# A change to a kernel

A Trainium2 kernel in raw Bass. Each change is traced through the code before it is run; then its result is given, and at the end why.

## The inputs

From the reference program:

~~~python
D_MODEL = 1024
BATCH = 1
SEQ = 512
DEPTH = 1
CONV_CH = D_MODEL
CONV_WIDTH = 31
HEAD_DIM = 64
N_Q_HEADS = D_MODEL // HEAD_DIM
N_KV_HEADS = N_Q_HEADS // 8
GROUP = N_Q_HEADS // N_KV_HEADS
WINDOW = 128
ROT_DIM = HEAD_DIM // 4
ROPE_THETA = 500000.0
W_CONV_COLS = 2 * CONV_CH
W_Q_COLS = N_Q_HEADS * HEAD_DIM
W_KV_COLS = N_KV_HEADS * HEAD_DIM
W_GATE_COLS = 2 * D_MODEL
IN_COLS = W_CONV_COLS + W_Q_COLS + 2 * W_KV_COLS + W_GATE_COLS
N_EXPERTS = 32
TOP_K = 4
D_EXPERT = D_MODEL
SWIGLU_LIMIT = 7.0
SWIGLU_ALPHA = 1.702
EXPERT_BLOCK = 128
RMS_EPS = 1e-5
LN_EPS = 1e-5
kernel_name = "hybrid_conformer_swa_sink_moe_block"
F32 = jnp.float32
_drawn_inputs = setup_inputs
def setup_inputs(seed: int = 0) -> dict:
    key = jax.random.key(seed)
    ks = jax.random.split(key, 20)
    L, D, C, E, F = DEPTH, D_MODEL, CONV_CH, N_EXPERTS, D_EXPERT
    nrm = lambda k, shape, fan: jax.random.normal(k, shape, F32) * (fan ** -0.5)
    x = jax.random.normal(ks[0], (BATCH, SEQ, D), F32)
    positions = jnp.broadcast_to(jnp.arange(SEQ, dtype=jnp.int32), (BATCH, SEQ))
    return {
        "x": x,
        "positions": positions,
        "g_mix_norm": 1.0 + 0.02 * jax.random.normal(ks[1], (L, D), F32),
        "w_in": nrm(ks[2], (L, D, IN_COLS), D),
        "w_dw": nrm(ks[3], (L, CONV_WIDTH, C), CONV_WIDTH),
        "b_dw": 0.01 * jax.random.normal(ks[4], (L, C), F32),
        "g_conv_ln": 1.0 + 0.02 * jax.random.normal(ks[5], (L, C), F32),
        "b_conv_ln": 0.01 * jax.random.normal(ks[6], (L, C), F32),
        "w_conv_out": nrm(ks[7], (L, C, D), C),
        "attn_sinks": 0.5 * jax.random.normal(ks[8], (L, N_Q_HEADS), F32),
        "w_attn_out": nrm(ks[9], (L, N_Q_HEADS * HEAD_DIM, D), N_Q_HEADS * HEAD_DIM),
        "w_out": nrm(ks[10], (L, D, D), D),
        "g_ffn_norm": 1.0 + 0.02 * jax.random.normal(ks[11], (L, D), F32),
        "w_router": nrm(ks[12], (L, D, E), D),
        "b_router": 0.01 * jax.random.normal(ks[13], (L, E), F32),
        "w_mlp1": nrm(ks[14], (L, E, D, 2 * F), D),
        "b_mlp1": 0.01 * jax.random.normal(ks[15], (L, E, 2 * F), F32),
        "w_mlp2": nrm(ks[16], (L, E, F, D), F),
        "b_mlp2": 0.01 * jax.random.normal(ks[17], (L, E, D), F32),
        "g_final": 1.0 + 0.02 * jax.random.normal(ks[18], (D,), F32),
    }
def setup_inputs(seed=0):
    import zlib
    import numpy as np
    out = dict(_drawn_inputs(seed))
    spreads = {}
    factors = {'b_conv_ln': 2.803, 'attn_sinks': 5.901, 'b_mlp1': 8.0, 'b_mlp2': 8.0, 'g_final': 2.906}
    for name, (base, spread) in spreads.items():
        noise = np.random.default_rng([zlib.crc32(name.encode()), seed]).standard_normal(out[name].shape)
        drawn = base * np.exp(spread * noise) if base else spread * noise
        out[name] = __import__('jax').numpy.asarray(drawn.astype(out[name].dtype))
    for name, factor in factors.items():
        out[name] = (out[name] * factor).astype(out[name].dtype)
    return out
~~~

## The kernel

This version passes the check below. Parts that the changes do not touch are left out, as marked.

~~~python
from contextlib import ExitStack
import numpy as np
import concourse.bass as bass
from concourse import mybir
F32 = mybir.dt.float32
F32R = mybir.dt.float32r
BF16 = mybir.dt.bfloat16
I32 = mybir.dt.int32
ALU = mybir.AluOpType
ACT = mybir.ActivationFunctionType
AX = mybir.AxisListType
P = 128
D = 1024
SEQ = 512
TT = SEQ // P
KB = D // P
TAPS = 31
# ... lines 18 to 25 left out
SCALE = HD ** -0.5
EPS = 1e-5
E = 32
TOPK = 4
CAP = 96
G = 32
NG = CAP // G
K_EACH = 4
PAIRS = KB // 2
FC = 256
# ... lines 36 to 39 left out
LIST = 3
# ... lines 41 to 53 left out
K_ID, K_MEAN, K_ONE, K_ROT, K_MASK = 0, 128, 256, 384, 512
K_FREQ = K_MASK + 512
K_HALFPI = K_FREQ + 1
K_P = K_HALFPI + 1
K_E = K_P + 1
K_TILE = K_E + E
K_SEG = K_TILE + TT
K_W = K_SEG + P
B_TRI, B_ONE, B_SLOT = 0, 128, 256
HOT = NG * P + CAP
PLACE = (0, 2 * G, G)
B_TOK = B_SLOT + HOT
B_W = B_TOK + TT * 3
V_DW, V_BDW, V_GLN, V_BLN, V_GMIX, V_BR = 0, 248, 256, 264, 272, 280
# ... lines 68 to 79 left out
NOWHERE = 1024.0
ROWS = SEQ * TOPK
# ... lines 82 to 84 left out
class Chain:
    def __init__(self, eng, sem):
        self.eng, self.sem, self.n = eng, sem, 0
    def add(self, ins):
        ins.then_inc(self.sem, 1)
        self.n += 1
    def sync(self, back=0, base=0):
        self.eng.wait_ge(self.sem, base + self.n - back)
    def link(self, ins, base=0):
        self.add(ins)
        self.sync(0, base)
def at(ap3, i):
    return ap3[:, bass.ds(i, 1), :].rearrange("p a n -> p (a n)")
def flat(x):
    return x[:, :, :].rearrange("p a n -> p (a n)")
def halves(ap, n):
    return ap.rearrange("p (a n) -> p a n", n=n)
# ... lines 102 to 108 stand in the diff
def heads_of(ap, u):
    hp, blk = (u // 8) * 4 + (u % 2) * 2, (u // 2) % 4
    return ap[:, hp:hp + 2, blk * WIN:(blk + 1) * WIN]
def dense_half(nc, t):
    bank = t.bank
    ident = t.kf[:, K_ID:K_ID + P]
    eps = t.eps[:, 0:1]
    with nc.Block() as block:
        @block.sync
        def _(sp):
            for q in range(4):
                sp.dma_start(t.xT[:, 2 * q:2 * q + 2, :], t.d_xT[:, 2 * q:2 * q + 2, :]).then_inc(t.s_xT[q], 16)
                if q == 0:
                    sp.dma_start(t.kf[:, :], t.d_kf).then_inc(t.s_kf, 16)
            for s in range(NSLOT):
                sp.dma_start(t.wring[:, s, :], t.d_dense[s]).then_inc(t.s_w[s], 16)
            with sp.Fori(1, C_KV // NSLOT) as r:
                for s in range(NSLOT):
                    sp.wait_ge(t.s_prod, (r - 1) * NSLOT + s + 1)
                    sp.dma_start(t.wring[:, s, :], t.d_dense[bass.ds(r * NSLOT + s, 1)].rearrange("a p n -> (a p) n")).then_inc(t.s_w[s], 16)
# ... lines 129 to 133 left out
            with sp.Fori(C_GATE // NSLOT + 1, N_CHUNK // NSLOT) as r:
                for s in range(NSLOT):
                    sp.wait_ge(t.s_prod, (r - 1) * NSLOT + s - 1)
                    sp.dma_start(t.wring[:, s, :], t.d_dense[bass.ds(r * NSLOT + s, 1)].rearrange("a p n -> (a p) n")).then_inc(t.s_w[s], 16)
# ... lines 138 to 151 left out
        def _(pool):
# ... lines 153 to 155 left out
            def weight_rest(slot, hi, count):
                pool.wait_ge(t.s_whi, count)
                pool.tensor_tensor(t.wlo[:, slot, :], t.wring[:, slot, :], hi.bitcast(F32), ALU.subtract).then_inc(t.s_wlo, 1)
            def rest(x, hi, lo, k, count):
                pool.wait_ge(t.s_hi, count)
                pool.tensor_tensor(lo[:, k, :], x[:, k, :], hi[:, k, :].bitcast(F32), ALU.subtract).then_inc(t.s_lo, 1)
# ... lines 162 to 202 left out
            for k in range(KB):
                n = C_AOUT + 2 + k
                weight_rest(n % NSLOT, upper(t, n), used(n))
# ... lines 206 to 211 stand in the diff
            act.dma_start(t.chan[:, :], t.d_chan).then_inc(t.s_const, 16)
            act.dma_start(t.pos_i[:, :], t.d_pos.partition_broadcast(P)).then_inc(t.s_const, 16)
            act.dma_start(t.sinks[:, :], t.d_sinks.partition_broadcast(P)).then_inc(t.s_const, 16)
            act.dma_start(t.wr[:, :], t.d_wr).then_inc(t.s_const, 16)
            def weight_upper(slot, hi, loaded):
                act.wait_ge(t.s_w[slot], loaded)
                act.activation(hi, t.wring[:, slot, :], ACT.Copy).then_inc(t.s_whi, 1)
# ... lines 219 to 226 left out
            act.activation(t.rstd[:, :], bank[7][:, :], ACT.Sqrt, bias=eps).then_inc(t.s_root, 1)
            for k in range(KB):
                act.wait_ge(t.s_uT, k + 1)
                act.activation(t.u_hi[:, k, :], t.uT[:, k, :], ACT.Copy).then_inc(t.s_hi, 1)
            act.wait_ge(t.s_ang, 2)
            act.activation(t.sin[:, :], t.ang[:, :], ACT.Sin).then_inc(t.s_rope, 1)
            act.activation(t.cos[:, :], t.cos[:, :], ACT.Sin, bias=t.kf[:, K_HALFPI:K_HALFPI + 1], scale=-1.0).then_inc(t.s_rope, 1)
            def taps(i, part):
                for x in range(2 * part, 2 * part + 2):
# ... lines 236 to 240 left out
                    act.activation(t.xcos[:, x % 2, :] if x else t.odd[:, :], t.cT[:, i, k:k + SEQ], ACT.Copy,
                                   scale=t.chan[:, V_DW + i * TAPS + k:V_DW + i * TAPS + k + 1]).then_inc(t.s_tapped, 1)
            for n in range(C_KV):
                act.wait_ge(t.s_prod, n + 1)
                source = bank[n % NSLOT][:, :]
                if n >= C_Q:
                    act.activation(t.qT[:, n - C_Q, :], source, ACT.Copy).then_inc(t.s_evac, 1)
                elif n % 2 == 0:
                    act.activation(t.cT[:, n // 2, HALO:CW], source, ACT.Copy).then_inc(t.s_evac, 1)
# ... lines 250 to 254 left out
            for n in (C_KV, C_KV + 1):
# ... lines 256 to 261 left out
                else:
                    act.activation(t.vT[:, :], bank[n % NSLOT][:, :], ACT.Copy).then_inc(t.s_evac, 1)
# ... lines 264 to 267 left out
            def exponentials(u):
                act.wait_ge(t.s_max, u + 1)
                for x in range(4):
                    act.activation(t.sm[:, u % 2, x, :], t.sm[:, u % 2, x, :], ACT.Exp, bias=t.negm[:, u, x:x + 1],
                                   scale=SCALE, accum_out=t.rsum[:, u, x:x + 1]).then_inc(t.s_exp, 1)
                act.activation(t.esink[:, u, :], t.esink[:, u, :], ACT.Exp).then_inc(t.s_exp, 1)
            def upper_rows(ks):
                for k in ks:
                    act.wait_ge(t.s_ln, k + 1)
                    act.activation(t.cv_hi[:, k, :], t.cv[:, k, :], ACT.Copy).then_inc(t.s_hi, 1)
            for n in range(C_GATE, C_COUT):
                i = n - C_GATE
                if i == I_VAR:
                    act.wait_ge(t.s_stat, 3)
                    act.activation(t.rstd[:, :], bank[7][:, :], ACT.Sqrt, bias=eps).then_inc(t.s_root, 1)
# ... lines 283 to 296 left out
                if i == 0:
                    act.wait_ge(t.s_vt, 1)
                    act.activation(t.v[:, 1:, :], halves(bank[4][:, :], P), ACT.Copy).then_inc(t.s_v, 1)
# ... lines 300 to 302 left out
                for k in range(4 * (i - I_VAR), 4 * (i - I_VAR) + 4) if i in (I_VAR, I_VAR + 1) else ():
                    act.wait_ge(t.s_lnt, k + 1)
                    act.activation(t.xT[:, k, :], t.cv[:, k, :], ACT.Sigmoid, bias=t.chan[:, V_BLN + k:V_BLN + k + 1],
                                   scale=t.chan[:, V_GLN + k:V_GLN + k + 1]).then_inc(t.s_lns, 1)
                    act.wait_ge(t.s_lns, k + 1)
                    act.activation(t.cv[:, k, :], t.cv[:, k, :], ACT.Identity, bias=t.chan[:, V_BLN + k:V_BLN + k + 1],
                                   scale=t.chan[:, V_GLN + k:V_GLN + k + 1]).then_inc(t.s_lna, 1)
# ... lines 310 to 312 left out
            for u in range(NU):
# ... lines 314 to 316 left out
                act.activation(t.pT[:, 0, :, :], halves(bank[4][:, :], P), ACT.Copy).then_inc(t.s_ept0, 1)
                act.wait_ge(t.s_pv, u + 1)
                act.activation(heads_of(t.o_hi, u), halves(bank[6][:, 0:2 * WIN], WIN), ACT.Copy).then_inc(t.s_eo, 1)
# ... lines 320 to 331 left out
            act.dma_start(t.gffn[:, :], t.d_gffn.partition_broadcast(P)).then_inc(t.s_late, 16)
            act.dma_start(t.b2[:, :], t.d_b2).then_inc(t.s_late, 16)
            act.dma_start(t.b1all[:, :], t.d_b1).then_inc(t.s_late, 16)
            for n in range(C_AOUT + 2, N_CHUNK):
# ... lines 336 to 338 left out
                if k < KB:
                    act.wait_ge(t.s_merge, KB + k + 1)
                    act.activation(t.mix_hi[:, k, :], t.mix[:, k, :], ACT.Copy).then_inc(t.s_hi, 1)
            act.activation(t.nv1[:, 0:1], t.eps[:, 0:1], ACT.Sqrt).then_inc(t.s_root, 1)
            for j in range(TT):
# ... lines 344 to 348 left out
                act.activation(t.ss[:, j:j + 1], t.ss[:, j:j + 1], ACT.Sqrt, bias=eps, scale=1.0 / D).then_inc(t.s_root, 1)
            for j in range(TT):
                act.wait_ge(t.s_ut, 2 * j + 1)
                act.activation(t.u2T[:, 0:4, j * P:(j + 1) * P], halves(bank[2 * (j % 2)][:, :], P), ACT.Copy).then_inc(t.s_eut0, 1)
# ... lines 353 to 358 stand in the diff
                for i, (a, b) in enumerate(((lhs_hi, rhs_hi), (lhs_lo, rhs_hi), (lhs_hi, rhs_lo))):
                    mm = pe.matmul(out, a, b, start=start and i == 0, stop=stop and i == 2)
# ... lines 361 to 369 left out
            def scores(u):
# ... lines 371 to 377 left out
                for x in range(2):
                    for half in range(2):
                        rows = slice(half * HD, half * HD + HD)
                        mm = pe.matmul(bank[2 * (u % 2) + half][:, x * 2 * WIN:(x + 1) * 2 * WIN], t.qT[rows, hp + x, blk * WIN:(blk + 1) * WIN],
# ... lines 382 to 397 left out
            for n in range(C_GATE, C_COUT):
                s, i = n % NSLOT, n - C_GATE
                if i == I_MEAN:
                    pe.wait_ge(t.s_csum, KB - 1)
                    pe.matmul(bank[6][:, :], t.kf[:, K_MEAN:K_MEAN + P], t.csum[:, 0, :], start=True, stop=True).then_inc(t.s_stat, 1)
                if i == I_VAR:
                    pe.wait_ge(t.s_csum, 2 * (KB - 1))
                    pe.matmul(bank[7][:, :], t.kf[:, K_MEAN:K_MEAN + P], t.csum[:, 1, :], start=True, stop=True).then_inc(t.s_stat, 1)
# ... lines 406 to 420 left out
                if i >= I_MEAN:
                    for j in range(2 * (i - I_MEAN), min(2 * (i - I_MEAN) + 2, KB + KV)):
# ... lines 423 to 426 left out
                        pe.matmul(bank[4 + j % 2][:, :], t.kf[:, K_ROT:K_ROT + P], rotated(t, j), start=True, stop=True).then_inc(t.s_swap, 1)
# ... lines 428 to 482 left out
            for j in range(TT):
# ... lines 484 to 489 left out
                for c in range(2):
                    for x in range(4):
                        k = 4 * c + x
                        mm = pe.transpose(bank[2 * (j % 2) + c][:, x * P:(x + 1) * P], t.u2[:, j, k * P:(k + 1) * P], ident)
# ... lines 494 to 496 left out
            for k in range(KB):
                for j in range(TT):
                    mm = pe.matmul(bank[4][E * j:E * (j + 1), 0:P], t.wr[:, k * E:(k + 1) * E], t.u2T[:, k, j * P:(j + 1) * P],
                                   start=(k == 0), stop=(k == KB - 1))
            mm.then_inc(t.s_route, 1)
            pe.wait_ge(t.s_lt, 1)
            pe.transpose(bank[5][:, 0:P], t.lT[:, :], ident).then_inc(t.s_route, 1)
            pe.wait_ge(t.s_sel, 1)
            selb = t.selb[:, :, :]
            pe.matmul(halves(bank[6][:, 0:TT * E], E), t.kb[:, B_TRI:B_TRI + P], selb, start=True, stop=False)
            for j in range(TT - 1):
                for i in range(j + 1, TT):
                    mm = pe.matmul(bank[6][:, i * E:(i + 1) * E], t.kb[:, B_ONE:B_ONE + P], t.selb[:, j, :], start=False, stop=(j == TT - 2))
            mm.then_inc(t.s_route, 1)
            for j in range(TT):
                mm = pe.matmul(bank[7][:, 0:E], t.kb[:, B_ONE:B_ONE + P], t.selb[:, j, :], start=(j == 0), stop=(j == TT - 1))
# ... lines 513 to 528 stand in the diff
            dve.memset(t.eps[:, :], EPS).then_inc(t.s_eps, 1)
            for k in range(1, KB, 2):
                dve.wait_ge(t.s_xT[k // 2], 16)
# ... lines 532 to 535 left out
            step.link(dve.reciprocal(t.rstd[:, :], t.rstd[:, :]))
            for k in range(KB):
                dve.scalar_tensor_tensor(t.uT[:, k, :], t.xT[:, k, :], t.chan[:, V_GMIX + k:V_GMIX + k + 1], t.rstd[:, :],
                                         ALU.mult, ALU.mult).then_inc(t.s_uT, 1)
            step.link(dve.tensor_copy(t.kb[:, :], t.kb32[:, :]))
            step.link(dve.tensor_copy(t.ang[:, :], t.pos_i[:, :]))
            step.link(dve.tensor_scalar(t.ang[:, :], t.ang[:, :], t.kf[:, K_FREQ:K_FREQ + 1], None, ALU.mult))
            step.link(dve.tensor_scalar(t.cos[:, :], t.ang[:, :], 1.0 / TWO_PI, ROUND, ALU.mult, ALU.add))
            step.link(dve.tensor_scalar(t.cos[:, :], t.cos[:, :], ROUND, None, ALU.subtract))
            for part in (PI_A, PI_B, PI_C):
                step.link(dve.scalar_tensor_tensor(t.ang[:, :], t.cos[:, :], -part, t.ang[:, :], ALU.mult, ALU.add))
# ... lines 547 to 551 left out
            with dve.Fori(0, KB) as i:
                conv = Chain(dve, t.s_tap)
# ... lines 554 to 573 left out
                dve.sem_inc(t.s_gated, 1)
            dve.wait_ge(t.s_stat, 2)
            for k in range(KB):
                dve.tensor_tensor(t.cv[:, k, :], t.cv[:, k, :], bank[6][:, :], ALU.subtract).then_inc(t.s_cent, 1)
            dve.wait_ge(t.s_rope, 2)
            dve.wait_ge(t.s_evac, C_KV + 1)
            for i in range(KB + KV):
# ... lines 581 to 586 left out
                if i == 2 * (I_VAR - I_MEAN) - 1:
# ... lines 588 to 590 left out
                    for k in range(KB):
                        dve.tensor_tensor(t.cv[:, k, :], t.cv[:, k, :], t.rstd[:, :], ALU.mult).then_inc(t.s_lnt, 1)
# ... lines 593 to 609 left out
            def output_rest(u):
                dve.wait_ge(t.s_eo, u + 1)
                dve.tensor_tensor(heads_of(t.o_lo, u), halves(bank[6][:, 0:2 * WIN], WIN), heads_of(t.o_hi, u).bitcast(F32), ALU.subtract).then_inc(t.s_olo, 1)
            def gate_conv(k):
                dve.wait_ge(t.s_prod, used(C_COUT + k))
                dve.tensor_tensor(t.mix[:, k, :], bank[7][:, :], t.gates[:, k, :], ALU.mult).then_inc(t.s_merge, 1)
            def probabilities(u):
# ... lines 617 to 622 left out
                dve.sem_inc(t.s_prob, 1)
# ... lines 624 to 631 left out
            for u in range(NU):
# ... lines 633 to 635 left out
                dve.tensor_copy(t.pT[:, 1, :, :], halves(bank[5][:, :], P)).then_inc(t.s_ept1, 1)
# ... lines 637 to 645 left out
            for k in range(KB):
                dve.wait_ge(t.s_prod, used(C_AOUT + k))
# ... lines 648 to 653 stand in the diff
                    dve.wait_ge(t.s_rows, j + 1)
                else:
                    dve.wait_ge(t.s_prod, used(N_CHUNK - 1))
                for c in range(2):
                    dve.tensor_tensor(t.h[:, j, c * SEQ:(c + 1) * SEQ], t.h[:, j, c * SEQ:(c + 1) * SEQ], bank[2 * j + c][:, :], ALU.add).then_inc(t.s_h, 1)
# ... lines 659 to 662 left out
            dve.wait_ge(t.s_late, 48)
# ... lines 664 to 673 left out
            dve.wait_ge(t.s_route, 1)
            dve.tensor_scalar(t.lT[:, :], bank[4][:, 0:P], t.chan[:, V_BR:V_BR + 1], None, ALU.add).then_inc(t.s_lt, 1)
            dve.wait_ge(t.s_route, 2)
            step.link(dve.tensor_copy(t.logits[:, :, :], halves(bank[5][:, 0:P], E)))
# ... lines 678 to 680 left out
            dve.tensor_scalar(t.nv1[:, :].unsqueeze(2), t.top[:, :, 0:1], -1.0, None, ALU.mult).then_inc(t.s_top, 1)
            v4 = t.top[:, :, TOPK - 1:TOPK].to_broadcast([P, TT, E])
            step.add(dve.tensor_tensor(t.sel[:, :, :], t.logits[:, :, :], v4, ALU.is_gt))
            step.link(dve.tensor_tensor(t.tie[:, :, :], t.logits[:, :, :], v4, ALU.is_equal))
            step.link(dve.tensor_reduce(t.room[:, :], t.sel[:, :, :], AX.X, ALU.add))
            step.link(dve.tensor_scalar(t.room[:, :], t.room[:, :], -1.0, float(TOPK), ALU.mult, ALU.add))
            def running(out, x):
                step.link(dve.tensor_tensor_scan(flat(out), t.kf[:, K_SEG:K_SEG + P], flat(x), 0.0, ALU.mult, ALU.add))
            running(t.rank, t.tie)
            step.link(dve.tensor_tensor(t.rank[:, :, :], t.rank[:, :, :], t.room[:, :].unsqueeze(2).to_broadcast([P, TT, E]), ALU.is_le))
# ... lines 691 to 693 left out
            dve.wait_ge(t.s_gexp, TT)
            step.link(dve.tensor_tensor(t.gate[:, :, :], t.gexp[:, :, :], t.sel[:, :, :], ALU.mult))
# ... lines 696 to 704 stand in the diff
            step.link(dve.tensor_scalar(t.tie[:, :, :], t.place[:, :, :], float(CAP), None, ALU.is_lt))
            step.link(dve.tensor_tensor(t.sel[:, :, :], t.sel[:, :, :], t.tie[:, :, :], ALU.subtract))
            running(t.rank, t.tie)
            running(t.late, t.sel)
            step.link(dve.tensor_tensor(t.late[:, :, :], t.late[:, :, :], t.rank[:, :, E - 1:E].to_broadcast([P, TT, E]), ALU.add))
# ... lines 710 to 769 stand in the diff
            with sp.Fori(1, n) as i:
                e = expert_of(sp, i)
                for q in range(PAIRS):
                    sp.wait_ge(t.s_w1used, i * PAIRS + (q + 1 - PAIRS))
                    sp.dma_start(t.w1[:, 2 * q:2 * q + 2, :], t.d_w1[bass.ds(e, 1), q].rearrange("e p a n -> (e p) a n")).then_inc(t.s_w1[q], 16)
                for q in range(2):
                    sp.wait_ge(t.s_w2used, i * 2 + (q - 1))
                    sp.dma_start(t.w2[:, 2 * q:2 * q + 2, :, :],
                                 t.d_w2[bass.ds(e, 1), q].rearrange("e p j a n -> (e p) j a n")).then_inc(t.s_w2[q], 16)
# ... lines 779 to 788 left out
                sp.wait_ge(t.s_res, j + 1)
                sp.dma_start(t.out[j * P:(j + 1) * P, :], t.u2[:, j, :]).then_inc(t.s_out, 16)
# ... lines 791 to 797 stand in the diff
            pool.memset(t.xg[:, :], 0.0).then_inc(t.s_blank, 1)
# ... lines 799 to 807 stand in the diff
                pool.sem_inc(t.s_go, 1)
                gather()
                pool.wait_ge(t.s_ysb, i * NG + NG + 1)
                pool.wait_ge(t.s_sidx, i + 1)
                pool.sem_inc(t.s_go, 1)
                pool.indirect_dma_start(out=t.d_y, out_offset=bass.IndirectOffsetOnAxis(ap=t.sidx[:, 0:1], axis=0), in_=t.ysb[:, :],
                                        in_offset=None, bounds_check=ROWS - 1, oob_is_err=False).then_inc(t.s_scat, 16)
            pool.wait_ge(t.s_gather, n * 16 + 32)
# ... lines 816 to 826 stand in the diff
                for half in range(2):
                    act.activation(t.b1[:, half * FC:(half + 1) * FC], bank[PY[half]][:, FC:], ACT.Copy).then_inc(t.s_b1, 1)
                for g in range(NG):
                    act.wait_ge(t.s_glu, i * NG + g + 1)
                    act.activation(t.sig[:, g, :], t.hb[:, g, 0:FC], ACT.Sigmoid, scale=ALPHA).then_inc(t.s_sig, 1)
                    if g == 1:
                        turn(i + 1)
                act.wait_ge(t.s_scat, i * 16)
                for g in range(NG):
# ... lines 836 to 839 left out
                    for c in range(4):
                        token = slice(c * G, (c + 1) * G)
                        out = act.activation(t.ysb[PLACE[g]:PLACE[g] + G, c * FC:(c + 1) * FC], bank[PY[g % 2]][token, 0:FC], ACT.Copy,
                                             scale=t.sgate[token, bass.ds(i * NG + g, 1)])
                    out.then_inc(t.s_ysb, 1)
            act.activation(t.nv1[:, 0:1], t.eps[:, 0:1], ACT.Sqrt).then_inc(t.s_froot, 1)
            for j in range(TT):
                act.wait_ge(t.s_sum, (TOPK - 1) * TT + j + 1)
                act.activation(t.u2[:, j, :], t.h[:, j, :], ACT.Square, accum_out=t.ss[:, j:j + 1]).then_inc(t.s_fss, 1)
                act.wait_ge(t.s_fss, j + 1)
# ... lines 850 to 858 stand in the diff
                        pe.matmul(bank[5][:, 4 * g:4 * g + 3], t.hot[:, j, g * P:(g + 1) * P], t.bring[:, j, bass.ds(e, 1), 3:6].rearrange("p a n -> p (a n)"),
                                  start=(j == 0), stop=(j == TT - 1))
                for j in range(TT):
                    mm = pe.matmul(bank[5][0:CAP, 32:39], t.hot[:, j, NG * P:], t.bring[:, j, bass.ds(e, 1), 0:7].rearrange("p a n -> p (a n)"),
                                   start=(j == 0), stop=(j == TT - 1), tile_position=(0, 0))
                mm.then_inc(t.s_disp, 1)
            def spread_bias(i):
                pe.wait_ge(t.s_pick, i + 1)
                for half in range(2):
                    mm = pe.matmul(bank[PY[half]][:, FC:], t.pick[:, :], t.b1all[:, half * FC:(half + 1) * FC], start=True, stop=True)
                mm.then_inc(t.s_spread, 1)
            def turn(i):
                pe.wait_ge(t.s_gather, i * 16 + 16)
                for c in range(2):
                    for x in range(4):
                        k = 4 * c + x
                        mm = pe.transpose(bank[PX[c]][:, x * CAP:(x + 1) * CAP], t.xg[0:CAP, k * P:(k + 1) * P], ident[0:CAP, 0:CAP])
                    mm.then_inc(t.s_xt, 1)
            def up(k, g):
                for c in range(4):
                    cols = t.w1[:, k, :].rearrange("p (a n) -> p a n", a=2)[:, :, c * FC:(c + 1) * FC]
                    mm = pe.matmul(halves(bank[g][c * G:(c + 1) * G, :], FC), t.xe[:, k, PLACE[g]:PLACE[g] + G], cols,
                                   start=(k == 0), stop=(k == KB - 1), tile_position=(0, c * G))
                return mm
            def after(sem):
                pe.matmul(bank[5][0:G, 2 * P:2 * P + 1], ident[:, 0:G], ident[:, 0:1], start=True, stop=True).then_inc(sem, 1)
# ... lines 885 to 909 left out
            def work(i, groups):
                last = groups - 1
                for k in range(K_EACH):
# ... lines 913 to 918 left out
                    if k == 1:
                        pe.wait_ge(t.s_slots, i + 3)
                        dispatch(i + 2)
# ... lines 922 to 939 left out
                turn(i + 1)
                down(i, 0, last)
                down(i, 1, last)
                if groups == NG:
# ... lines 944 to 959 stand in the diff
                pe.wait_ge(t.s_ae, i * NG + 1)
                tokens = pe.value_load(t.lists[0:1, bass.ds(i + 2 * P, 1)], min_val=0, max_val=SEQ)
                with pe.If(tokens > (NG - 1) * G):
                    work(i, NG)
                with pe.Else():
# ... lines 965 to 978 stand in the diff
                chain.sync(0, base)
                ins.then_inc(t.s_hot, 1)
            def slots(i, chain, base):
                dve.wait_ge(t.s_disp, i + 1)
                chain.add(dve.tensor_copy(t.slot[:, :, :], bank[5][:, 0:12].rearrange("p (a n) -> p a n", n=4)[:, :, 0:3]))
                dve.tensor_copy(t.rowf[:, 0:7], bank[5][0:CAP, 32:39]).then_inc(t.s_slots, 1)
                chain.sync(0, base)
                dve.wait_ge(t.s_slots, i + 2)
                if not isinstance(i, int) or i:
                    dve.wait_ge(t.s_gather, i * 16)
                row, spare = t.rowf[:, 7:8], t.rowf[:, 8:9]
                chain.add(dve.tensor_tensor(row, t.rowf[:, 0:1], t.rowf[:, 1:2], ALU.add))
                chain.link(dve.tensor_scalar(spare, t.rowf[:, 2:3], -SKIPPED, SKIPPED, ALU.mult, ALU.add), base)
                dve.scalar_tensor_tensor(t.gidx[0:CAP, :], row, 0.25, spare, ALU.mult, ALU.add).then_inc(t.s_gidx, 1)
                chain.add(dve.tensor_tensor(spare, spare, t.rowf[:, 6:7], ALU.add))
                chain.link(dve.tensor_tensor(t.slot[:, :, 0], t.slot[:, :, 0], t.slot[:, :, 1], ALU.add), base)
# ... lines 995 to 1001 stand in the diff
                dve.tensor_copy(t.xe[:, 4:8, :], halves(bank[PX[1]][:, 0:4 * CAP], CAP)).then_inc(t.s_xe, 1)
            def gated(i, g, chain, base):
# ... lines 1004 to 1011 left out
                dve.tensor_scalar(t.hb[:, g, 0:FC], t.hb[:, g, 0:FC], LIMIT, None, ALU.min).then_inc(t.s_glu, 1)
                chain.link(dve.tensor_scalar(t.hb[:, g, FC:], t.hb[:, g, FC:], LIMIT, -LIMIT, ALU.min, ALU.max), base)
                dve.wait_ge(t.s_glu, i * NG + g + 1)
                chain.link(dve.scalar_tensor_tensor(t.a[:, g, :], t.hb[:, g, FC:], 1.0, t.hb[:, g, 0:FC], ALU.add, ALU.mult), base)
# ... lines 1016 to 1018 left out
            def turned(i, g):
                dve.wait_ge(t.s_at, i * NG + g + 1)
# ... lines 1021 to 1036 stand in the diff
            with dve.Fori(0, n) as i:
                step, base = Chain(dve, t.s_step), i * STEPS
                find(i + 2, step, base)
                slots(i + 2, step, base)
                dve.wait_ge(t.s_spread, i + 1)
                dve.sem_inc(t.s_passed, 1)
                pick(i + 1)
                dve.wait_ge(t.s_scat, i * 16)
                dve.tensor_copy(t.sidx[:, :], t.srow[:, bass.ds(i, 1)]).then_inc(t.s_sidx, 1)
                for g in range(NG):
                    gated(i, g, step, base)
                    swiglu(i, g)
                    if g == 1:
                        turn(i + 1)
                    turned(i, g)
                assert step.n == STEPS, step.n
            for r in range(TOPK - 1):
                dve.wait_ge(t.s_early[r], 16)
                for j in range(TT):
                    if r:
                        dve.wait_ge(t.s_sum, (r - 1) * TT + j + 1)
                    dve.tensor_tensor(t.h[:, j, :], t.h[:, j, :], t.early[r][:, j, :], ALU.add).then_inc(t.s_sum, 1)
# ... lines 1059 to 1073 left out
def build(nc, io):
    with ExitStack() as ctx:
# ... lines 1076 to 1098 left out
        def sem(name):
            return ctx.enter_context(nc.semaphore(name))
# ... lines 1101 to 1123 left out
        uT, uT_r = rounded("uT", [P, 4096])
        t.uT = halves(uT[:, :], SEQ)
# ... lines 1126 to 1130 left out
        t.xe = halves(ring[:, 1024:1792], CAP)
        t.hb = halves(ring[:, 1792:3328], 2 * FC)
        t.sig = halves(ring[:, 3328:4096], FC)
        mix, mix_r = rounded("mix", [P, 4096])
        t.mix = t.u2T = halves(mix[:, :], SEQ)
        t.u_hi = t.mix_lo = halves(mix_r[:, :], SEQ)
        t.a = halves(mix[:, 0:768], FC)
        t.aT = mix[:, 768:1536].rearrange("p (g x n) -> p g x n", g=NG, x=2)
        t.ysb = mix[0:CAP, 1536:2560]
        t.hot = halves(mix[:, 2560:2560 + TT * HOT // 2].bitcast(BF16), HOT)
# ... lines 1141 to 1145 left out
        pT = sb("pT", [P, 1024])
        t.pT, t.b1all = pT[:, :].rearrange("p (k x n) -> p k x n", k=2, x=4), pT[:, 0:2 * FC]
        rope, rope_r = rounded("rope", [P, 1024])
        t.sin, t.cos, t.kb32 = rope[:, 0:512], rope[:, 512:1024], rope[:, 0:B_W]
        angles, angles_r = rounded("angles", [P, 1024])
        t.ang, t.pos_i = angles[:, 0:512], angles[:, 512:1024].bitcast(I32)
# ... lines 1152 to 1157 stand in the diff
        t.ss, t.nv1, t.room = (sb(x, [P, TT]) for x in ("ss", "nv1", "room"))
        t.lT, t.diag, t.first = (sb(x, [P, P]) for x in ("lT", "diag", "first"))
        t.gT = halves(t.odd[:, :], P)
        t.pick = t.lT
        t.logits, t.sel, t.tie, t.rank, t.gexp, t.gate, t.place = (
            sb(x, [P, TT, E]) for x in ("logits", "sel", "tie", "rank", "gexp", "gate", "place"))
        t.late = t.logits
        t.selb, t.top = sb("selb", [P, TT, E], BF16), sb("top", [P, TT, 8])
        t.cnt, t.more, t.run, t.below = (sb(x, [P, E]) for x in ("cnt", "more", "run", "below"))
        t.tmp, t.listcol, t.lists = sb("tmp", [P, 4]), sb("listcol", [P, LIST]), sb("lists", [1, LIST * P], I32)
        t.bring = sb("bring", [P, TT, E, 8], BF16)
        t.slot, t.rowf, t.gidx, t.sidx = sb("slot", [P, NG, 3]), sb("rowf", [CAP, 9]), sb("gidx", [P, 1], I32), sb("sidx", [CAP, 1], I32)
        t.srow, t.sgate = sb("srow", [CAP, 64]), sb("sgate", [P, NG * 64])
        t.bank = [ctx.enter_context(nc.psum_tensor(f"bank{i}", [P, 512], F32)) for i in range(8)]
# ... lines 1172 to 1203 left out
        t.s_late = sem("s_late")
# ... lines 1205 to 1220 left out
        t.s_route = sem("s_route")
        t.s_lt = sem("s_lt")
        t.s_sel = sem("s_sel")
        t.s_gate = sem("s_gate")
        t.s_gT = sem("s_gT")
        t.s_acc = sem("s_acc")
        t.s_bias = sem("s_bias")
        t.s_diag = sem("s_diag")
        t.s_first = sem("s_first")
        t.s_efirst = sem("s_efirst")
        t.s_dve = sem("s_dve")
        t.s_tap = sem("s_tap")
        t.s_third = sem("s_third")
# ... lines 1234 to 1239 stand in the diff
        t.s_listrow = sem("s_listrow")
        t.s_rows = sem("s_rows")
# ... lines 1242 to 1244 left out
        t.s_sum = sem("s_sum")
# ... lines 1246 to 1285 left out
def constants():
    p = np.arange(P)
    kf = np.zeros((P, K_W), np.float32)
# ... lines 1289 to 1308 left out
    kb = np.zeros((P, B_W), np.float32)
# ... lines 1310 to 1318 left out
def lay_out(a):
# ... lines 1320 to 1330 left out
    kf, kb = constants()
# ... lines 1332 to 1356 left out
~~~

## The check

Each version is built for the chip and then run in the instruction-level simulator with its race detector on. The run must end, and the outputs must be finite and agree with the reference within bounds. A version can fail by a data race, a semaphore race, a deadlock, NaN or inf, wrong values, a read of memory that it has not written, or a refusal by the build. The simulator fills memory that was never written with NaN and refuses most reads of bytes that still belong to an earlier tile.

## Change 1, to the kernel above

~~~diff
--- before.py
+++ after.py
@@ -102,7 +102,7 @@
 def rotated(t, j):
     return t.kT[:, j, WIN:] if j < KV else t.qT[:, j - KV, :]
 def bias_part(x):
-    return x % TT, x // TT, (0, 1, 2, 3, 6, 7, 0, 1)[x]
+    return x % TT, x // TT, (0, 1, 6)[x % 3]
 def gated_bias(pe, t, x):
     j, c, b = bias_part(x)
     pe.matmul(t.bank[b][:, :], t.gT[:, j, :], t.b2[:, c * SEQ:(c + 1) * SEQ], start=True, stop=True).then_inc(t.s_bias, 1)
@@ -206,6 +206,11 @@
                 rest(t.mix, t.mix_hi, t.mix_lo, k, 2 * KB + k + 1)
             for n in range(C_WOUT + 2, N_CHUNK):
                 weight_rest(n % NSLOT, upper(t, n), used(n))
+            for part in (3, 4):
+                pool.wait_ge(t.s_split, part - 2)
+                if part > 3:
+                    pool.wait_ge(t.s_left, 1)
+                pool.tensor_tensor(t.gexp[:, :, :], (t.gate if part == 3 else t.gexp)[:, :, :], t.bring[:, :, :, part], ALU.subtract).then_inc(t.s_left, 1)
         @block.scalar
         def _(act):
             act.dma_start(t.kb32[:, :], t.d_kb).then_inc(t.s_const, 16)
@@ -353,6 +358,14 @@
             act.wait_ge(t.s_top, 1)
             for j in range(TT):
                 act.activation(t.gexp[:, j, :], t.logits[:, j, :], ACT.Exp, bias=t.nv1[:, j:j + 1]).then_inc(t.s_gexp, 1)
+            act.wait_ge(t.s_gate, 1)
+            act.activation(t.bring[:, :, :, 3], t.gate[:, :, :], ACT.Copy).then_inc(t.s_split, 1)
+            act.wait_ge(t.s_route, 5)
+            for j in range(TT):
+                act.activation(t.gT[:, j, :], bank[5][:, P:2 * P], ACT.Copy, scale=t.kf[:, K_TILE + j:K_TILE + j + 1]).then_inc(t.s_gT, 1)
+            for part in (4, 5):
+                act.wait_ge(t.s_left, part - 3)
+                act.activation(t.bring[:, :, :, part], t.gexp[:, :, :], ACT.Copy).then_inc(t.s_split, 1)
         @block.tensor
         def _(pe):
             def parts(out, lhs_hi, lhs_lo, rhs_hi, rhs_lo, start, stop):
@@ -513,16 +526,6 @@
             mm.then_inc(t.s_route, 1)
             pe.wait_ge(t.s_gate, 1)
             pe.transpose(bank[5][:, P:2 * P], t.gate[:, :, :].rearrange("p a n -> p (a n)"), ident).then_inc(t.s_route, 1)
-            pe.wait_ge(t.s_gT, TT)
-            pe.wait_ge(t.s_late, 48)
-            for x in range(TT):
-                gated_bias(pe, t, x)
-            pe.wait_ge(t.s_list, 1)
-            for c in range(LIST):
-                mm = pe.matmul(bank[7][0:1, c * P:(c + 1) * P], t.listcol[:, c:c + 1], ident, start=True, stop=True)
-            mm.then_inc(t.s_listrow, 1)
-            pe.wait_ge(t.s_diag, 1)
-            pe.matmul(bank[4][:, 0:P], t.kf[:, K_ONE:K_ONE + P], t.diag[:, :], start=True, stop=True).then_inc(t.s_first, 1)
         @block.vector
         def _(dve):
             step = Chain(dve, t.s_dve)
@@ -648,6 +651,8 @@
                 step.link(dve.tensor_tensor(t.odd[:, :], bank[(C_AOUT + k) % NSLOT][:, :], t.gates[:, KB + k, :], ALU.mult))
                 dve.tensor_tensor(t.mix[:, k, :], t.mix[:, k, :], t.odd[:, :], ALU.add).then_inc(t.s_merge, 1)
                 dve.wait_ge(t.s_merge, KB + k + 1)
+            for j in range(TT):
+                dve.tensor_copy(t.bring[:, j, :, 0:3], t.kb[:, B_TOK + 3 * j:B_TOK + 3 * j + 3].unsqueeze(1).to_broadcast([P, E, 3])).then_inc(t.s_tok, 1)
             dve.wait_ge(t.s_x, 16)
             def residual(j):
                 if j < TT - 1:
@@ -696,9 +701,6 @@
             step.link(dve.tensor_reduce(t.room[:, :], t.gate[:, :, :], AX.X, ALU.add))
             step.link(dve.reciprocal(t.room[:, :], t.room[:, :]))
             dve.tensor_tensor(t.gate[:, :, :], t.gate[:, :, :], t.room[:, :].unsqueeze(2).to_broadcast([P, TT, E]), ALU.mult).then_inc(t.s_gate, 1)
-            dve.wait_ge(t.s_route, 5)
-            for j in range(TT):
-                dve.tensor_scalar(t.gT[:, j, :], bank[5][:, P:2 * P], t.kf[:, K_TILE + j:K_TILE + j + 1], None, ALU.mult).then_inc(t.s_gT, 1)
             dve.wait_ge(t.s_route, 4)
             step.link(dve.tensor_scalar(t.tie[:, :, :], t.sel[:, :, :], -UNROUTED, UNROUTED, ALU.mult, ALU.add))
             step.link(dve.tensor_tensor(t.place[:, :, :], halves(bank[6][:, 0:TT * E], E), t.tie[:, :, :], ALU.add))
@@ -710,60 +712,19 @@
             step.add(dve.tensor_tensor(t.rank[:, :, :], t.rank[:, :, :], t.tie[:, :, :], ALU.mult))
             step.link(dve.tensor_tensor(t.late[:, :, :], t.late[:, :, :], t.sel[:, :, :], ALU.mult))
             step.link(dve.scalar_tensor_tensor(t.bring[:, :, :, 6], t.rank[:, :, :], 1.0, t.late[:, :, :], ALU.subtract, ALU.add))
-            step.link(dve.tensor_copy(t.cnt[:, :], bank[7][:, 0:E]))
-            step.link(dve.tensor_scalar(t.more[:, :], t.cnt[:, :], float(CAP), None, ALU.is_gt))
-            for m in range(2, -(-SEQ // CAP)):
-                step.link(dve.scalar_tensor_tensor(t.more[:, :], t.cnt[:, :], float(CAP * m), t.more[:, :], ALU.is_gt, ALU.add))
-            step.link(dve.tensor_tensor_scan(t.run[:, :], t.kf[:, K_ONE:K_ONE + E], t.more[:, :], 0.0, ALU.mult, ALU.add))
-            extra, own, before, isx = (t.tmp[:, c:c + 1] for c in range(4))
-            pnum = t.kf[:, K_P:K_P + 1]
-            step.link(dve.tensor_scalar(extra, pnum, float(E), None, ALU.subtract))
-            step.add(dve.tensor_scalar(isx, pnum, float(E), None, ALU.is_ge))
-            step.link(dve.tensor_scalar(t.below[:, :], t.run[:, :], extra, None, ALU.is_le))
-            step.link(dve.tensor_reduce(own, t.below[:, :], AX.X, ALU.add))
-            step.link(dve.tensor_tensor(t.below[:, :], t.below[:, :], t.more[:, :], ALU.mult))
-            step.link(dve.tensor_reduce(before, t.below[:, :], AX.X, ALU.add))
-            step.link(dve.tensor_scalar(own, own, float(E - 1), pnum, ALU.min, ALU.subtract))
-            step.link(dve.tensor_tensor(own, own, isx, ALU.mult))
-            step.add(dve.tensor_scalar(t.listcol[:, 0:1], own, pnum, None, ALU.add))
-            step.link(dve.tensor_tensor(extra, extra, before, ALU.subtract))
-            step.link(dve.tensor_scalar(extra, extra, 1.0, float(CAP), ALU.add, ALU.mult))
-            step.link(dve.tensor_tensor(extra, extra, isx, ALU.mult))
-            step.link(dve.tensor_scalar(isx, pnum, t.run[:, E - 1:E], float(E), ALU.subtract, ALU.is_ge))
-            step.link(dve.scalar_tensor_tensor(extra, isx, NOWHERE, extra, ALU.mult, ALU.add))
-            step.add(dve.tensor_scalar(t.listcol[:, 1:2], t.run[:, E - 1:E], pnum, float(E), ALU.subtract, ALU.add))
-            step.link(dve.tensor_scalar(own, own, pnum, None, ALU.add))
-            step.link(dve.tensor_scalar(t.below[:, :], t.kf[:, K_E:K_E + E], own, None, ALU.is_equal))
-            step.link(dve.tensor_tensor(t.below[:, :], t.below[:, :], t.cnt[:, :], ALU.mult))
-            step.link(dve.tensor_reduce(own, t.below[:, :], AX.X, ALU.add))
-            step.link(dve.tensor_tensor(own, own, extra, ALU.subtract))
-            step.link(dve.tensor_scalar(t.listcol[:, 2:3], own, 0.0, None, ALU.max))
-            dve.sem_inc(t.s_list, 1)
-            dve.tensor_scalar(t.diag[:, :], ident, extra, None, ALU.mult).then_inc(t.s_diag, 1)
-            dve.wait_ge(t.s_listrow, 1)
-            step.link(dve.tensor_copy(t.lists[:, :], bank[7][0:1, 0:LIST * P]))
-            for j in range(TT):
-                step.add(dve.tensor_copy(t.bring[:, j, :, 0:3], t.kb[:, B_TOK + 3 * j:B_TOK + 3 * j + 3].unsqueeze(1).to_broadcast([P, E, 3])))
-            dve.wait_ge(t.s_gate, 1)
-            dve.wait_ge(t.s_gT, TT)
-            step.link(dve.tensor_copy(t.bring[:, :, :, 3], t.gate[:, :, :]))
-            step.link(dve.tensor_tensor(t.gate[:, :, :], t.gate[:, :, :], t.bring[:, :, :, 3], ALU.subtract))
-            step.link(dve.tensor_copy(t.bring[:, :, :, 4], t.gate[:, :, :]))
-            step.link(dve.tensor_tensor(t.gate[:, :, :], t.gate[:, :, :], t.bring[:, :, :, 4], ALU.subtract))
-            step.link(dve.tensor_copy(t.bring[:, :, :, 5], t.gate[:, :, :]))
-            dve.wait_ge(t.s_first, 1)
-            dve.tensor_copy(t.first[:, :], bank[4][:, 0:P]).then_inc(t.s_efirst, 1)
 def mixture(nc, t):
     bank = t.bank
     ident = t.kf[:, K_ID:K_ID + P]
     PT, PX, PY = (5, 0, 1), (3, 4), (6, 7)
     with nc.Block() as block:
+        first = 0
         def expert_of(eng, i):
             return eng.value_load(t.lists[0:1, bass.ds(i, 1)], min_val=0, max_val=E - 1)
         def piece_count(eng):
             return eng.value_load(t.lists[0:1, P:P + 1], min_val=E, max_val=E + MORE)
         @block.sync
         def _(sp):
+            sp.wait_ge(t.s_lists, 1)
             n = piece_count(sp)
             last = sp.value_load(t.lists[0:1, P + 1:P + 2], min_val=E - 1, max_val=E + MORE - 1)
             sp.dma_start(t.gfin[:, :], t.d_gfin.partition_broadcast(P)).then_inc(t.s_fin, 16)
@@ -791,7 +752,6 @@
             sp.wait_ge(t.s_out, 16 * TT)
         @block.gpsimd
         def _(pool):
-            n = piece_count(pool)
             def gather():
                 pool.indirect_dma_start(out=t.xg[:, :], out_offset=None, in_=t.d_u2, in_offset=bass.IndirectOffsetOnAxis(ap=t.gidx[:, 0:1], axis=0),
                                         bounds_check=SEQ - 1, oob_is_err=False).then_inc(t.s_gather, 16)
@@ -799,9 +759,20 @@
             pool.wait_ge(t.s_blank, 2)
             pool.wait_ge(t.s_gidx, 1)
             gather()
+            pool.wait_ge(t.s_lists, 1)
+            n = piece_count(pool)
+            def add_bias(x):
+                j, c, b = bias_part(x)
+                half = t.h[:, j, c * SEQ:(c + 1) * SEQ]
+                pool.wait_ge(t.s_kept, x + 1)
+                pool.tensor_tensor(half, half, t.kept[x], ALU.add).then_inc(t.s_acc, 1)
+            for x in (6, 7, 0, 1):
+                add_bias(x)
             pool.wait_ge(t.s_gidx, 2)
             pool.wait_ge(t.s_xt, 2)
             gather()
+            for x in range(2, 6):
+                add_bias(x)
             with pool.Fori(0, n) as i:
                 pool.wait_ge(t.s_gidx, i + 3)
                 pool.wait_ge(t.s_xt, i * 2 + 4)
@@ -816,11 +787,16 @@
             pool.wait_ge(t.s_scat, n * 16)
         @block.scalar
         def _(act):
-            n = piece_count(act)
             def turn(i):
                 act.wait_ge(t.s_xt, i * 2 + 1)
                 act.activation(t.xe[:, 0:4, :], halves(bank[PX[0]][:, 0:4 * CAP], CAP), ACT.Copy).then_inc(t.s_xe, 1)
+            for x in range(2 * TT):
+                act.wait_ge(t.s_bias, x + 1)
+                act.activation(t.kept[x], bank[bias_part(x)[2]][:, :], ACT.Copy).then_inc(t.s_kept, 1)
             turn(0)
+            act.wait_ge(t.s_acc, 2)
+            act.wait_ge(t.s_lists, 1)
+            n = piece_count(act)
             with act.Fori(0, n) as i:
                 act.wait_ge(t.s_spread, i + 1)
                 act.wait_ge(t.s_hfree, i * NG + NG)
@@ -850,9 +826,8 @@
                 act.activation(t.ss[:, j:j + 1], t.ss[:, j:j + 1], ACT.Sqrt, bias=t.eps[:, 0:1], scale=1.0 / D).then_inc(t.s_froot, 1)
         @block.tensor
         def _(pe):
-            n = piece_count(pe)
             def dispatch(i):
-                e = expert_of(pe, i)
+                e = expert_of(pe, i) if i is not first else 0
                 pe.wait_ge(t.s_hot, i + 1)
                 for g in range(NG):
                     for j in range(TT):
@@ -944,16 +919,26 @@
                     down(i, 2, last)
                 else:
                     after(t.s_y)
-            dispatch(0)
-            for x in range(TT, 2 * TT):
-                if x >= TT + 2:
-                    pe.wait_ge(t.s_acc, x - TT - 1)
+            dispatch(first)
+            pe.wait_ge(t.s_gT, TT)
+            pe.wait_ge(t.s_late, 48)
+            for x in range(2 * TT):
+                if x >= 3:
+                    pe.wait_ge(t.s_kept, x - 2)
                 gated_bias(pe, t, x)
-            pe.wait_ge(t.s_acc, TT)
+            turn(0)
+            pe.wait_ge(t.s_list, 1)
+            for c in range(LIST):
+                mm = pe.matmul(bank[7][0:1, c * P:(c + 1) * P], t.listcol[:, c:c + 1], ident, start=True, stop=True)
+            mm.then_inc(t.s_listrow, 1)
+            pe.wait_ge(t.s_diag, 1)
+            pe.matmul(bank[2][:, 0:P], t.kf[:, K_ONE:K_ONE + P], t.diag[:, :], start=True, stop=True).then_inc(t.s_first, 1)
+            pe.wait_ge(t.s_lists, 1)
+            n = piece_count(pe)
             pe.wait_ge(t.s_slots, 2)
             dispatch(1)
-            turn(0)
-            pe.wait_ge(t.s_acc, 2 * TT)
+            pe.wait_ge(t.s_kept, 2 * TT)
+            pe.wait_ge(t.s_efirst, 1)
             with pe.Fori(0, n) as i:
                 pe.wait_ge(t.s_xe, i * 2 + 2)
                 pe.wait_ge(t.s_hfree, i * NG + NG)
@@ -965,14 +950,13 @@
                     work(i, NG - 1)
         @block.vector
         def _(dve):
-            n = piece_count(dve)
             dve.sem_inc(t.s_hfree, NG)
             dve.sem_inc(t.s_ysb, 1)
             dve.sem_inc(t.s_ae, 1)
             def find(i, chain, base):
-                e = expert_of(dve, i)
+                e = expert_of(dve, i) if i is not first else 0
                 for j in range(TT):
-                    ins = dve.tensor_scalar(t.hot[:, j, :], t.kb[:, B_SLOT:B_SLOT + HOT], t.first[:, bass.ds(i, 1)],
+                    ins = dve.tensor_scalar(t.hot[:, j, :], t.kb[:, B_SLOT:B_SLOT + HOT], t.first[:, bass.ds(i, 1)] if i is not first else 0.0,
                                             t.place[:, j, bass.ds(e, 1)], ALU.add, ALU.is_equal)
                     if j < TT - 1:
                         chain.add(ins)
@@ -995,7 +979,7 @@
                 chain.add(dve.tensor_tensor(t.srow[:, bass.ds(i, 1)], row, spare, ALU.add))
                 chain.link(dve.tensor_tensor(t.sgate[:, bass.ds(i * NG, NG)], t.slot[:, :, 0], t.slot[:, :, 2], ALU.add), base)
             def pick(i):
-                e = expert_of(dve, i)
+                e = expert_of(dve, i) if i is not first else 0
                 dve.tensor_copy(halves(t.pick[:, :], G), t.kf[:, bass.ds(e * 4 + K_ID, 4)].unsqueeze(2).to_broadcast([P, 4, G])).then_inc(t.s_pick, 1)
             def turn(i):
                 dve.wait_ge(t.s_xt, i * 2 + 2)
@@ -1021,16 +1005,50 @@
                 dve.tensor_copy(t.aT[:, g, :, :], halves(bank[PT[g]][:, 0:2 * P], P)).then_inc(t.s_ae, 1)
             dve.memset(t.gidx[CAP:P, :], int(SKIPPED)).then_inc(t.s_blank, 1)
             pre = Chain(dve, t.s_pre)
-            pick(0)
             dve.sem_inc(t.s_slots, 1)
-            find(0, pre, 0)
-            slots(0, pre, 0)
+            find(first, pre, 0)
+            work = Chain(dve, t.s_work)
+            dve.wait_ge(t.s_route, 4)
+            work.link(dve.tensor_copy(t.cnt[:, :], bank[7][:, 0:E]))
+            work.link(dve.tensor_scalar(t.more[:, :], t.cnt[:, :], float(CAP), None, ALU.is_gt))
+            for m in range(2, -(-SEQ // CAP)):
+                work.link(dve.scalar_tensor_tensor(t.more[:, :], t.cnt[:, :], float(CAP * m), t.more[:, :], ALU.is_gt, ALU.add))
+            work.link(dve.tensor_tensor_scan(t.run[:, :], t.kf[:, K_ONE:K_ONE + E], t.more[:, :], 0.0, ALU.mult, ALU.add))
+            slots(first, pre, 0)
+            extra, own, before, isx = (t.tmp[:, c:c + 1] for c in range(4))
+            pnum = t.kf[:, K_P:K_P + 1]
+            work.link(dve.tensor_scalar(extra, pnum, float(E), None, ALU.subtract))
+            work.add(dve.tensor_scalar(isx, pnum, float(E), None, ALU.is_ge))
+            work.link(dve.tensor_scalar(t.below[:, :], t.run[:, :], extra, None, ALU.is_le))
+            work.link(dve.tensor_reduce(own, t.below[:, :], AX.X, ALU.add))
+            work.link(dve.tensor_tensor(t.below[:, :], t.below[:, :], t.more[:, :], ALU.mult))
+            work.link(dve.tensor_reduce(before, t.below[:, :], AX.X, ALU.add))
+            work.link(dve.tensor_scalar(own, own, float(E - 1), pnum, ALU.min, ALU.subtract))
+            work.link(dve.tensor_tensor(own, own, isx, ALU.mult))
+            work.add(dve.tensor_scalar(t.listcol[:, 0:1], own, pnum, None, ALU.add))
+            work.link(dve.tensor_tensor(extra, extra, before, ALU.subtract))
+            work.link(dve.tensor_scalar(extra, extra, 1.0, float(CAP), ALU.add, ALU.mult))
+            work.link(dve.tensor_tensor(extra, extra, isx, ALU.mult))
+            work.link(dve.tensor_scalar(isx, pnum, t.run[:, E - 1:E], float(E), ALU.subtract, ALU.is_ge))
+            work.link(dve.scalar_tensor_tensor(extra, isx, NOWHERE, extra, ALU.mult, ALU.add))
+            work.add(dve.tensor_scalar(t.listcol[:, 1:2], t.run[:, E - 1:E], pnum, float(E), ALU.subtract, ALU.add))
+            work.link(dve.tensor_scalar(own, own, pnum, None, ALU.add))
+            work.link(dve.tensor_scalar(t.below[:, :], t.kf[:, K_E:K_E + E], own, None, ALU.is_equal))
+            work.link(dve.tensor_tensor(t.below[:, :], t.below[:, :], t.cnt[:, :], ALU.mult))
+            work.link(dve.tensor_reduce(own, t.below[:, :], AX.X, ALU.add))
+            work.link(dve.tensor_tensor(own, own, extra, ALU.subtract))
+            work.link(dve.tensor_scalar(t.listcol[:, 2:3], own, 0.0, None, ALU.max))
+            dve.sem_inc(t.s_list, 1)
+            dve.tensor_scalar(t.diag[:, :], ident, extra, None, ALU.mult).then_inc(t.s_diag, 1)
+            dve.wait_ge(t.s_listrow, 1)
+            dve.tensor_copy(t.lists[:, :], bank[7][0:1, 0:LIST * P]).then_inc(t.s_lists, 1)
+            dve.wait_ge(t.s_first, 1)
+            dve.tensor_copy(t.first[:, :], bank[2][:, 0:P]).then_inc(t.s_efirst, 1)
+            dve.wait_ge(t.s_efirst, 1)
+            dve.wait_ge(t.s_lists, 1)
+            n = piece_count(dve)
+            pick(first)
             find(1, pre, 0)
-            for x in range(2 * TT):
-                j, c, b = bias_part(x)
-                half = t.h[:, j, c * SEQ:(c + 1) * SEQ]
-                dve.wait_ge(t.s_bias, x + 1)
-                dve.tensor_tensor(half, half, bank[b][:, :], ALU.add).then_inc(t.s_acc, 1)
             turn(0)
             slots(1, pre, 0)
             STEPS = 3 + 7 + 2 * NG
@@ -1152,6 +1170,8 @@
         t.xcos = halves(angles[:, :], 512)
         t.hi_late = (rope_r[:, :], angles_r[:, :])
         t.rstd, t.odd, t.b1 = (sb(x, [P, 512]) for x in ("rstd", "odd", "b1"))
+        t.kept = tuple(rope[:, x * SEQ:(x + 1) * SEQ] for x in range(2)) + tuple(angles[:, x * SEQ:(x + 1) * SEQ] for x in range(2)) + (
+            t.rstd[:, :], pT[:, 2 * FC:4 * FC], mix[:, 1536:2048], mix[:, 2048:2560])
         t.kf, t.kb, t.chan = sb("kf", [P, K_W]), sb("kb", [P, B_W], BF16), sb("chan", [P, V_W])
         t.sinks, t.wr, t.eps = sb("sinks_sb", [P, HEADS]), sb("wr", [P, KB * E]), sb("eps", [P, 1])
         t.negm, t.rsum, t.esink, t.mx = (sb(x, [P, NU, 4]) for x in ("negm", "rsum", "esink", "mx"))
@@ -1234,6 +1254,12 @@
         t.s_tapped = sem("s_tapped")
         t.s_zero = sem("s_zero")
         t.s_scat = sem("s_scat")
+        t.s_split = sem("s_split")
+        t.s_left = sem("s_left")
+        t.s_lists = sem("s_lists")
+        t.s_work = sem("s_work")
+        t.s_kept = sem("s_kept")
+        t.s_tok = sem("s_tok")
         t.s_x = sem("s_x")
         t.s_u2out = sem("s_u2out")
         t.s_list = sem("s_list")
~~~

### Trace

1. Hunks in order.
- `bias_part`: the banks become 0, 1, 6 by `x % 3`.
- Pool, dense half: two subtractions into `t.gexp`; `s_split`, `s_left`.
- ACT, dense half: `bring` parts 3, 4, 5; `t.gT` from bank 5.
- PE, dense half: four gated biases, list row and `first` matmul removed.
- DVE, dense half: `bring` 0:3 moves earlier (`s_tok`); `gT`, list arithmetic and gate splitting leave.
- Mixture: `first = 0`; each engine loads the piece count after `s_lists`.
- Pool adds the biases from `t.kept`; ACT fills `t.kept`.
- PE order: dispatch(first), eight biases, turn(0), list row into bank 7, diag into bank 2, dispatch(1).
- DVE: find, slots and list work interleaved, with chain `s_work`.
- `t.kept` aliases rope, angles, `rstd`, pT and mix. Six semaphores are new.

2. Gate split. ACT waits `s_gate` 1, writes part 3, and `s_split` becomes 1. Pool computes gexp = gate - part3, `s_left` 1. ACT waits `s_left` 1, writes part 4, `s_split` 2. Pool waits `s_split` 2 and `s_left` 1, then subtracts in place, `s_left` 2. ACT waits 2 and writes part 5, `s_split` 3. Does Pool overwrite `gexp` while DVE reads it? The DVE read is `step.link(... t.gexp ... t.sel ...)`, complete before `s_gate`. `t.gate` is no longer rewritten. All operands are SBUF, so Pool is legal. Closed.

3. `gT` on ACT. `s_route` counts bank 4, the bank 5 transpose, bank 6, bank 7, then the gate transpose as 5. ACT waits 5 and reads bank 5, columns 128:256, while DVE reads bank 6. `t.gT` is `t.odd`, whose last DVE reads were ordered by `s_merge` and come long before route 5. The ACT scale is a [P,1] SBUF operand, which is allowed. Closed.

4. Does PE in the mixture see part 5 and `bring` 0:3 with no wait on `s_split` or `s_tok`? The old mixture began with `n = piece_count(pe)` and no wait, on lists DVE wrote in the previous Block, so the Block end orders the engines. The old last DVE write, `t.first`, was also followed across that boundary by `find(0)` with no printed wait, so the end covers completion too. That closes it for ACT and Pool tails.

5. Bias ring. PE: x=0 bank 0, x=1 bank 1, x=2 bank 6; x=3 bank 0 waits `s_kept` 1; x=5 bank 6 waits 3; x=7 bank 1 waits 5, and kept 4 is the last user of bank 1. ACT waits `s_bias` x+1 each trip. ACT reads one bank while PE writes another, as PSUM collisions require. Bank 6 was last read for `t.place` before the Block end. Closed.

6. Bank 7. The DVE copy of `bank[7][:, 0:E]` moved into the mixture. Can the list row overwrite it first? The row waits `s_list` 1, which is incremented after `work.link` on `cnt`. The row is read into `t.lists`, and PE waits `s_lists` before anything later touches bank 7. Bank 2 receives the diag product; PE waits `s_efirst` 1 before the loop whose `up` writes it. turn(0) uses banks 3 and 4, which is why the product left bank 4. Closed.

7. Expert 0 without lists. Position 0: `own` is multiplied by isx = 0 and pnum = 0 is added, so expert 0. `extra` is 0, and NOWHERE needs 0 - run >= 32, which is false. So `first[0]` is 0 and the immediate 0.0 agrees. Inside the loops i is a runtime value, so `i is not first` holds; dispatch(1) and find(1) load after `s_lists`. pick(first) gives e = 0. Closed.

8. Cycle check. DVE find(first) gives `s_hot` 1; PE dispatch(first) gives `s_disp` 1; slots(first) has `s_slots` 1 from `sem_inc` and raises it to 2, then `s_gidx` 1. Pool issues gather before waiting `s_lists`. PE's biases need only ACT copies. turn(0) needs `s_gather` 16. DVE reaches `s_list` without PE beyond dispatch, then waits `s_listrow`; PE supplies it after turn(0). ACT turn(0) needs `s_xt` 1, then `s_acc` 2; Pool passes `s_lists` and adds x=6 and 7 at `s_kept` 7 and 8, already produced. DVE goes on to find(1), PE dispatch(1) and slots(1); `s_gidx` 2 releases the second gather, with `s_xt` 2 protecting `xg`. No cycle.

9. Chains. `pre` and `work` have separate semaphores. Each `work.link` waits the whole `work` count, including the added isx and listcol writes. `hot` is rewritten by find(1) only after slots(first) waited `s_disp` 1. Closed.

10. `t.kept` bytes. kept 5 is pT 512:1024, and `b1all` is pT 0:512, disjoint. kept 6 and 7 are mix 1536:2560, between `aT` (ending 1536) and `hot` (2560:3520, as 4*480/2 = 960). They lie on `ysb`; ACT writes `ysb` only after `act.wait_ge(t.s_acc, 2)`, and Pool adds x=6 and 7 first. Rope, angles and `rstd` have no printed later user in the mixture; some alias lines are left out. No fault printed.

11. `t.h`. Who waits for Pool's sums x = 0..5? `s_acc` reaches 8, yet the only printed wait is for 2. DVE's tail waits `s_early[r]` and reads `t.h`. The old DVE did these sums itself. The remaining path is Pool order: add_bias 2 to 5, then the second gather precede the loop, each expert's scatter is issued later, and `s_early` belongs to DMAs presumably after the scatter; those sync lines are left out. The Trainium skill's PSUM page says Pool's queue is strict FIFO, but its GPSIMD page says consecutive Pool instructions are no barrier between Q7 cores, and completion gates only what waits on the instruction's own semaphore. So the later DMAs do not strictly certify those sums. In the code, `out.then_inc(t.s_ysb, 1)` on the last of four ACT writes is accepted as covering the earlier three, so completion in order on one engine is credited; whether a Pool DMA inherits it is not printed. In time, every gather, expert and scatter lies between, so values are safe. This stays a possible race, not a shown one.

12. Weighing. Counts, banks, aliases and the expert 0 shortcut close. The one open item is the untested `s_acc` 3 to 8 against DVE's tail, a possible data race if a Pool-issued DMA is not credited with earlier Pool work. The riskiest access closed by a line is ACT's `ysb` over kept 6 and 7, closed by `act.wait_ge(t.s_acc, 2)`. A pass is the likelier forecast, with a data race as the alternative.

Verdict before the run: it passes the check (chance of passing: 68 in 100).

### Result

The version failed with a data race.

~~~text
RaceCondition: Single-core race (core 0)
READ(uT) without proper synchronization with prior op WRITE(uT) which is Pool instruction #174, but this READ is only synchronized with Pool instructions through #168.
Prior Instruction I-4485 :  PL TensorTensor wait:S[s_kept]>=5 out=[dt.float32@uT_set+512:[[4096, 128], [1, 512]]] in=[dt.float32@uT_set+512:[[4096, 128], [1, 512]], dt.float32@rstd_set:[[512, 128], [1, 512]]] op=AluOpType.add  update:S[s_acc]++1
[cut]
~~~

## Trying a fix

Step 11 found it. Prior instruction #174, waiting `s_kept>=5` and adding `rstd_set` into `uT_set+512`, is `add_bias(4)` into `t.h`. The reader's line is cut; likely DVE's tail, ordered only through #168. It must count `s_acc` to `2 * TT`.

~~~diff
--- before.py
+++ after.py
@@ -1069,4 +1069,5 @@
                     turned(i, g)
                 assert step.n == STEPS, step.n
+            dve.wait_ge(t.s_acc, 2 * TT)
             for r in range(TOPK - 1):
                 dve.wait_ge(t.s_early[r], 16)
~~~

The eight `add_bias` calls raise `s_acc` to exactly `2 * TT`, so DVE's tail now follows every Pool write of `t.h`, and ACT's later reads follow through `s_sum`. Pool makes these adds before its loop and needs nothing from the tail, so no cycle arises. What remains is a hidden fault in left-out tail lines, such as an alias of a `t.kept` buffer. A pass is much likelier. Chance of passing: 86 in 100.

The patched version passed the check.

The run confirms that ordering DVE's tail after all eight adds clears the race; the patched version was not run on a chip. The patch cures the fault and keeps the adds on Pool. It gives up only freedom for the tail to start before the sums complete. That DVE's tail is the reader was inferred, since the reader's line is cut; the pass supports it. That `t.h` lies on the `uT` bytes is shown by the message: the output of `add_bias(4)` is `t.h[:, 0, 512:1024]`, and the message prints it as `uT_set+512`.

## Why change 1 failed

A read on another engine needs a wait or a barrier that covers the Pool write itself: the message shows this read synchronized with Pool only through #168, and the GPSIMD page says that completion gates what waits on the instruction's semaphore. Before the change DVE made the adds, and PE waited for all eight `s_acc` counts before its loop. On a chip, at least 32 expert pieces lie between; actual harm is unclear and not run.

The trace in hindsight. Step 11 found the site and stated the gap: `s_acc` reaches 8 and the only printed wait is for 2. It then called the values safe "in time", which is not an ordering. It also cited `out.then_inc(t.s_ysb, 1)`, where a later instruction on ACT carries the count, and left open whether a Pool DMA inherits that order. The ACT case says nothing about DVE waiting on a DMA's semaphore, since a DMA completes apart from the Pool adds queued before it.

Step 11 also misread the Pool order. The second `gather()` is issued before `add_bias` 2 to 5, not after, and the first comes before all eight adds, so not every gather lies between the sums and the tail.

Step 12 named the open item but still ranked a pass first. The moved work shows why it should not have: a DVE-to-DVE dependence became Pool-to-DVE, and `pe.wait_ge(t.s_acc, 2 * TT)` became `pe.wait_ge(t.s_kept, 2 * TT)`, which certifies ACT's copies and not the sums. The recounts of banks and of the `kept` aliases in steps 5 and 10 agree with the printed code.

To carry over. When an accumulation moves to another engine, check that the path to each reader holds a wait that covers the writes it reads. Neither elapsed time nor the semaphore of a later DMA from that engine by itself certifies its earlier compute writes.
